# A change to a kernel

A Trainium2 kernel in raw Bass. Each change is traced through the code before it is run; then its result is given, and at the end why.

## The inputs

From the reference program:

~~~python
D_MODEL = 1024
BATCH = 1
SEQ = 256
DEPTH = 2
CONV_CH = D_MODEL // 4
CONV_WIDTH = 31
MOBA_HEADS = 4
MOBA_HEAD_DIM = D_MODEL // 16
MOBA_WIDTH = MOBA_HEADS * MOBA_HEAD_DIM
MOBA_BLOCK = 256
MOBA_TOPK = 3
MOBA_Q_CHUNK = 64
GLA_HEADS = 4
GLA_WIDTH = D_MODEL // 2
GLA_DV = GLA_WIDTH // GLA_HEADS
GLA_DK = GLA_DV // 2
GLA_GATE_RANK = 16
GLA_TAU = 16.0
GLA_CHUNK = 32
MIX_WIDTH = CONV_CH + MOBA_WIDTH + GLA_WIDTH
D_FF = 2816
FFN_CONV_WIDTH = 3
NORM_EPS = 1e-6
NEG_INF = -1e30
COL_A = 2 * CONV_CH
COL_B = 3 * MOBA_WIDTH
COL_C_Q = GLA_HEADS * GLA_DK
COL_C_K = GLA_HEADS * GLA_DK
COL_C_V = GLA_WIDTH
COL_C_G = GLA_GATE_RANK
COL_C_R = GLA_WIDTH
COL_C = COL_C_Q + COL_C_K + COL_C_V + COL_C_G + COL_C_R
IN_COLS = COL_A + COL_B + COL_C
CTX_LEN = 256
GRID_W = 64
HEAD_DIM = 64
N_HEADS = D_MODEL // HEAD_DIM
NA_HEADS = N_HEADS // 2
WA_HEADS = N_HEADS - NA_HEADS
WA_KV_HEADS = max(1, WA_HEADS // 4)
NA_KH = 8
NA_KW = 16
WA_WINDOW = 128
WA_BLOCK = 128
N_MOD = 9
def setup_inputs(seed=0):
    out = dict(first_inputs(seed))
    for name, value in second_inputs(seed + 1).items():
        if name != "x":
            out[name + "_2"] = value
    return out
def setup_inputs(seed=0):
    import zlib
    import numpy as np
    out = dict(_drawn_inputs(seed))
    spreads = {}
    factors = {'conv_b': 2.856,
     'conv_ln_b': 5.712,
     'ffn_conv_b': 2.914,
     'b_ada_2': 2.778,
     'norm_g_2': 8.0,
     'qk_norm_g_2': 8.0,
     'na_rpb_2': 8.0,
     'wa_sink_2': 8.0}
    for name, (base, spread) in spreads.items():
        noise = np.random.default_rng([zlib.crc32(name.encode()), seed]).standard_normal(out[name].shape)
        drawn = base * np.exp(spread * noise) if base else spread * noise
        out[name] = __import__('jax').numpy.asarray(drawn.astype(out[name].dtype))
    for name, factor in factors.items():
        out[name] = (out[name] * factor).astype(out[name].dtype)
    return out
~~~

## The kernel

This version passes the check below. Parts that the changes do not touch are left out, as marked.

~~~python
from contextlib import ExitStack
import numpy as np
import concourse.bass as bass
from concourse import mybir
F32 = mybir.dt.float32
F32R = mybir.dt.float32r
I32 = mybir.dt.int32
ALU = mybir.AluOpType
ACT = mybir.ActivationFunctionType
AX = mybir.AxisListType
P = 128
D = 1024
KT = D // P
SEQ = 256
CTX = 256
DEPTH = 2
# ... lines 17 to 23 left out
RING = 4
AHEAD = 3
UNIT = 1024
BURST = 2
ADA_RING = 2 * BURST
N_MOD = 9
MODS = N_MOD * KT
# ... lines 31 to 42 left out
for _l in range(DEPTH):
# ... lines 44 to 54 left out
    _col(f"b_ada{_l}", MODS)
# ... lines 56 to 61 left out
N_PAR = _n
# ... lines 63 to 67 left out
class Stage:
    def __init__(self, kind, n_units, at, l=0, N=SEQ, blk=0, which=0, m0=0, pairs=0, ffn=0, gate=None, n=0,
                 last=False):
        self.kind, self.n_units = kind, n_units
        self.l, self.N, self.blk, self.which = l, N, blk, which
        self.m0, self.pairs, self.ffn, self.gate = m0, pairs, ffn, gate
        self.n, self.last = n, last
        self.u = at["u"]
        self.tok = at["tok"]
        self.h = at["h"]
        self.rs = at["rs"]
        self.sq = at["sq"]
        self.nm = at["nm"]
        self.ia = at["ia"]
        self.hid = at["hid"]
        self.grp = at["grp"]
        self.sunk = at["sunk"]
        self.ada = at["ada"]
class Group:
    def __init__(self, i, tok, nk, q, k, v, scale=1.0, mask=None, sink=None, sinks=None, si=0, out=None, yi=0,
                 dst=None, ada=None):
        self.i, self.tok, self.nk, self.scale = i, tok, nk, scale
        self.q, self.k, self.v, self.mask = q, k, v, mask
        self.sink, self.sinks, self.si = sink, sinks, si
        self.out, self.yi, self.dst = out, yi, dst
        self.ada = ada
# ... lines 94 to 97 left out
def make_plan():
    c = dict(u=0, tok=0, h=0, rs=0, sq=0, nm=0, ia=0, hid=0, grp=0, sunk=0, ada=0)
    stages = []
    def add(kind, units=0, more=(), **kw):
        stages.append(Stage(kind, units, c, **kw))
        c["u"] += units
        for name, n in dict(more).items():
            c[name] += n
    def ffn(l, N, blk, which=0, gate=None):
# ... lines 107 to 113 stand in the diff
        n = 2 * BURST if blk == 1 or (l == 0 and which < 2) else 0
        add("norm", more=dict(tok=1, h=8, rs=1, sq=1, nm=1, ada=n), l=l, N=N, blk=blk, which=which, n=n)
# ... lines 116 to 122 stand in the diff
    add("final", more=dict(tok=1, rs=1, sq=1, ada=2 * BURST), l=0, N=SEQ, blk=1, n=2 * BURST)
    assert c["ada"] == MODS
    for l in range(DEPTH):
        last = l == DEPTH - 1
        n2 = SEQ if last else SEQ + CTX
        add("mods", l=l)
        norm(l, SEQ + CTX, 2, 0)
        ffn(l, SEQ + CTX, 2, 0, 0)
        norm(l, SEQ + CTX, 2, 1)
        add("in2", units=18, more=dict(tok=5, ia=4), l=l, last=last)
        n = 4 * 2 * 2 * (n2 // SEQ)
        add("att2", more=dict(tok=1 + 4 + 8 + n, rs=1, grp=n, sunk=n // 2, ada=0 if last else BURST * n), l=l, last=last)
        add("out", units=8, more=dict(tok=2), l=l, N=n2, blk=2, gate=1)
        norm(l, n2, 2, 2)
        ffn(l, n2, 2, 1, 2)
# ... lines 138 to 140 left out
def bcast_last(ap, n):
    return ap.unsqueeze(2).to_broadcast([ap.shape[0], ap.shape[1], n])
# ... lines 143 to 149 left out
def up_loop(eng, st, split, post):
    for j in range(4):
        split(st.u + j)
    def macro(k, more):
        for j in range(4):
            split(st.u + 4 * (1 + k) + j, more)
            post(j, st.tok + k, k + more)
    turns = (st.pairs - 1) // 2
# ... lines 158 to 164 left out
    for k in range(2 * turns, st.pairs - 1):
        macro(k, 0)
    for j in range(4):
        post(j, st.tok + st.pairs - 1, st.pairs - 1)
class Semaphores:
    def __init__(self, new):
# ... lines 171 to 177 left out
        self.ada_used = new("ada_used")
        self.evac = new("evac")
# ... lines 180 to 209 left out
        self.gate_min = new("gate_min")
# ... lines 211 to 219 left out
        self.attn_sb = new("attn_sb")
# ... lines 221 to 225 left out
        self.ln_out = new("ln_out")
        self.ln_act = new("ln_act")
        self.mix_y = new("mix_y")
# ... lines 229 to 234 left out
        self.ada_in = [new(f"ada_in{i}") for i in range(ADA_RING)]
def build_kernel(nc, xT, ctxT, wstream, adastream, par, const, imask, outT):
    with ExitStack() as ctx:
# ... lines 238 to 246 left out
        PAR = sb("PAR", [P, N_PAR])
        CON = sb("CON", [P, N_CONST])
        MASKI = sb("MASKI", [P, P], I32)
        MOD = sb("MOD", [P, DEPTH, MODS, 2])
# ... lines 251 to 264 left out
        base = (nc.sbuf_base + 31) // 32 * 32
# ... lines 266 to 278 left out
        Q = at("Q", 0, [P, 8, 512])
        KM = at("KM", 16 * K, [P, 5, 512])
# ... lines 281 to 292 left out
        HC = at("HC", 52 * K, [P, 2, HALO + SEQ])
# ... lines 294 to 309 left out
        def ps(tok):
            return psum[tok % 2]
        S = Semaphores(lambda name: ctx.enter_context(nc.semaphore(name)))
        raw_in, ada_in = S.raw_in, S.ada_in
# ... lines 314 to 316 left out
        def par1(name, i=0, rows=slice(0, P)):
            o = _par[name] + i
            return PAR[rows, o:o + 1]
        ident = con("ident", 128)
        N_LOADS = 5
        def gain_of(st, kt, half):
            if st.blk == 1:
                return par1(("mix_g", "ffn_g")[st.which] + str(st.l), kt)
            return GAIN[:, st.which, kt, half:half + 1]
        def shift_of(st, kt, half):
            return MOD[:, st.l, 3 * st.which * KT + kt, half:half + 1]
# ... lines 328 to 331 left out
        def groups1(st):
            out = []
            causal = con("causal", 512)
            for t in range(2):
                for qt in range(2):
                    out.append(Group(
                        i=st.grp + len(out), tok=st.tok + 1 + len(out), nk=SEQ, scale=0.125,
# ... lines 339 to 345 stand in the diff
            band = con("band", 512)
            bias = BT[:, :, :].rearrange("p (h e) c -> p h (e c)", e=6)
            for qt in range(2 if st.last else 4):
                for wa in range(2):
                    for t in range(4):
# ... lines 351 to 353 left out
                        g = Group(i=st.grp + n, tok=st.tok + 13 + n, yi=st.grp + n - 4 * DEPTH, nk=nk,
# ... lines 355 to 358 left out
                        if wa:
                            o = _par[f"sink{st.l}"] + 2 * t
                            g.sinks = PAR[:, o:o + 2]
                            g.sink = lambda h, o=o: PAR[:, o + h:o + h + 1]
                            g.si = st.sunk + sum(x.sink is not None for x in out)
# ... lines 364 to 368 left out
                        a = st.ada + BURST * n
                        g.ada = a if a < ADA_UNITS else None
# ... lines 371 to 376 left out
        def _(sp):
            sp.dma_start(X[:, :, 0:SEQ], xT).then_inc(S.loaded, 16)
            sp.dma_start(CON[:, :], const).then_inc(S.loaded, 16)
            sp.dma_start(PAR[:, :], par).then_inc(S.loaded, 16)
            sp.dma_start(X[:, :, SEQ:512], ctxT).then_inc(S.loaded, 16)
            sp.dma_start(MASKI[:, :], imask).then_inc(S.loaded, 16)
            def load(slot, unit, lo_needed):
                wait(sp, S.w_lo, lo_needed)
                sp.dma_start(W_raw[:, slot, :], wstream[bass.ds(unit * P, P), :]).then_inc(raw_in[slot], 16)
# ... lines 386 to 393 left out
            sp.wait_ge(S.evac, TOTAL["tok"])
# ... lines 395 to 397 left out
        def _(pool):
            for a in range(ADA_RING):
                pool.dma_start(A_raw[:, a, :], adastream[P * a:P * a + P, :]).then_inc(ada_in[a], 16)
            pool.memset(AT[:, :, :], 0.0).then_inc(S.at_zero, 1)
            with pool.Fori(1, ADA_UNITS // ADA_RING) as i:
                for j in range(ADA_RING):
                    pool.wait_ge(S.ada_used, i * ADA_RING + j - ADA_RING + 1)
                    pool.dma_start(A_raw[:, j, :], adastream[bass.ds(i * ADA_RING * P + j * P, P), :]).then_inc(ada_in[j], 16)
        @block.tensor
        def _(pe):
            def three(out, wl, wh, xl, xh, start, stop):
                pe.matmul(out, wl, xh, start=start, stop=False, skip_group_check=True)
                pe.matmul(out, wh, xl, start=False, stop=False, skip_group_check=True)
                return pe.matmul(out, wh, xh, start=False, stop=stop, skip_group_check=True)
            def open_token(tok):
                wait(pe, S.evac, tok - 1)
            def feat_unit(ub, m, tok, q, N, h_wait):
                slot = (ub) % RING
                pe.wait_ge(S.w_lo, ub + 1 + 4 * m)
                for t in range(2):
                    for k in range(4):
                        kt = 4 * (q % 2) + k
                        if h_wait is not None:
                            wait(pe, S.h_ready, h_wait(kt))
                        c = slice(256 * k + 128 * t, 256 * k + 128 * t + 128)
                        mm = three(ps(tok)[:, 2 * (q // 2) + t, 0:N], W_lo[:, slot, c], W_hi[:, slot, c],
                                   H_lo[:, kt, 0:N], H_hi[:, kt, 0:N], kt == 0, kt == KT - 1)
# ... lines 425 to 429 left out
            def token_macro(ub, tok, N, width):
                for q in range(2 * width):
                    slot = (ub + q) % RING
                    pe.wait_ge(S.w_lo, ub + q + 1)
                    for tt in range(N // P):
                        for k in range(4):
                            kt = 4 * (q % 2) + k
                            o = (q // 2) * 256
                            three_t(ps(tok)[:, tt, o:o + 256], kt, slice(P * tt, P * tt + P), slot,
# ... lines 439 to 441 left out
            def three_t(out, kt, tk, slot, w, start=None, stop=None):
                start = (kt == 0) if start is None else start
                stop = (kt == KT - 1) if stop is None else stop
                pe.matmul(out, H_lo[:, kt, tk], W_hi[:, slot, w], start=start, stop=False, skip_group_check=True)
                pe.matmul(out, H_hi[:, kt, tk], W_lo[:, slot, w], start=False, stop=False, skip_group_check=True)
                product.last = pe.matmul(out, H_hi[:, kt, tk], W_hi[:, slot, w], start=False, stop=stop,
# ... lines 448 to 460 stand in the diff
                    for i, b in enumerate(blocks):
                        mm = pe.matmul(ps(tok)[:, 0, width * c:width * c + width], b, rhs,
                                       start=(i == 0), stop=(i == len(blocks) - 1), skip_group_check=True)
                mm.then_inc(S.stats, 1)
            def spread(tok, st_rs, outs):
                pe.wait_ge(S.rstd, st_rs + 1)
                for out, src, rep in outs:
                    if rep == P:
                        mm = pe.transpose(out, src.to_broadcast([P, P]), ident)
                    for h in range(2 if rep == 64 else 0):
                        mm = pe.matmul(out[64 * h:64 * h + 64], src[:, h:h + 1].to_broadcast([P, 64]), ident,
                                       start=True, stop=True, skip_group_check=True)
                return mm
            def norm(st):
# ... lines 475 to 488 stand in the diff
                feat_macro(st.u, 0, tok, SEQ, hw)
                feat_macro(st.u + 4, 0, tok + 1, SEQ)
# ... lines 491 to 494 left out
                for kt in range(KT):
                    c = slice(P * kt, P * kt + P)
                    mm = three(ps(tok + 2)[:, 2, 0:SEQ], W_lo[:, ub % RING, c], W_hi[:, ub % RING, c],
                               H_lo[:, kt, 0:SEQ], H_hi[:, kt, 0:SEQ], kt == 0, kt == KT - 1)
# ... lines 499 to 503 left out
            def scores(g):
                open_token(g.tok)
                for h in range(2):
                    b = slice(64 * h, 64 * h + 64)
                    mm = pe.matmul(ps(g.tok)[:, h, 0:g.nk], g.q[b], g.k[b], start=True, stop=True,
                                   skip_group_check=True)
                mm.then_inc(S.scores, 1)
            def probs_t(g):
                pe.wait_ge(S.probs, g.i + 1)
                for h in range(2):
                    for kb in range(g.nk // P):
                        mm = pe.transpose(ps(g.tok)[:, 2 + h, P * kb:P * kb + P],
                                          PR[:, g.i % 2, h, P * kb:P * kb + P], ident)
# ... lines 517 to 524 stand in the diff
                        mm = pe.matmul(ps(g.tok)[64 * h:64 * h + 64, 0, 0:P], g.v(h, kb),
# ... lines 526 to 531 stand in the diff
                    probs_t(g)
                    if i + 1 < len(gs):
                        scores(gs[i + 1])
                    weighted(g)
            def att1(st):
                l, tok = st.l, st.tok
                open_token(tok)
                pe.wait_ge(S.evac, tok)
                for t in range(2):
                    o = _par[f"gate_w{l}"] + P * t
# ... lines 542 to 547 stand in the diff
                pe.wait_ge(S.gla_in, l + 1)
                for tt in range(2):
                    for t in range(2):
# ... lines 551 to 553 left out
                for tt in range(2):
                    for pair in range(2):
                        for par_ in range(2):
# ... lines 557 to 559 left out
                            mm = pe.matmul(ps(tok)[:, 1 + par_, c:c + P], KG[b, pair, tk], QG[b, pair, tk],
                                           start=True, stop=True, skip_group_check=True)
# ... lines 562 to 565 left out
                for c in range(NCH - 1):
                    r = slice(CHUNK * (c % 4), CHUNK * (c % 4) + CHUNK)
                    for h in range(4):
                        o = (c // 4) * 256 + (h // 2) * 128
                        mm = pe.matmul(ps(tok)[64 * (h % 2):64 * (h % 2) + 64, c % 4, o:o + P],
# ... lines 571 to 576 stand in the diff
                pe.wait_ge(S.state, 16 * (l + 1))
                for h in range(4):
                    b = slice(64 * (h % 2), 64 * (h % 2) + 64)
                    for tt in range(2):
                        o = (h // 2) * SEQ + tt * P
                        pe.matmul(ps(tok)[:, h % 2, o:o + P], VG[:, tt, P * h:P * h + P],
                                  AT[:, 4 * (h % 2) + 2 * tt + h // 2, :], start=True, stop=False,
                                  skip_group_check=True)
                        for c in range(4 * tt, 4 * tt + 4):
# ... lines 586 to 588 left out
                            mm = pe.matmul(ps(tok)[:, h % 2, o2:o2 + CHUNK], ST[b, c, h // 2, :],
                                           QG[b, h // 2, CHUNK * c:CHUNK * c + CHUNK], start=False,
                                           stop=(c == 4 * tt + 3), skip_group_check=True)
                mm.then_inc(S.gla_o, 1)
                tok += 1
                open_token(tok)
                pe.wait_ge(S.tap, 2 * TAPS * (l + 1))
                for t in range(2):
# ... lines 597 to 605 stand in the diff
                tok += 1
                open_token(tok)
# ... lines 608 to 613 stand in the diff
                mm.then_inc(S.rstd_b, 1)
                tok += 1
                open_token(tok)
# ... lines 617 to 622 stand in the diff
                mm.then_inc(S.rstd_b, 1)
            def out_proj(st):
                wait(pe, S.h_ready, st.h)
                pe.wait_ge(S.evac, st.tok)
                for m in range(2):
                    feat_macro(st.u + 4 * m, 0, st.tok + m, st.N)
            def up(st):
                hw = lambda kt: st.h - 8 + kt + 1
# ... lines 631 to 644 stand in the diff
                    with pe.Fori(0, rest // 2) as i:
                        for b in range(2):
                            macro(st.tok + 1 + b, st.u + 4 * (1 + b), 2 * i, st.tok + b + 2 * i)
# ... lines 648 to 651 left out
                for m in range(1 + 2 * (rest // 2), st.pairs):
                    macro(st.tok + m, st.u + 4 * m, 0, st.tok + m - 1)
            def down(st):
                for hf in range(2):
                    tok = st.tok + hf
                    open_token(tok)
                    for j in range(st.pairs):
                        u = st.u + hf * st.pairs + j
                        pe.wait_ge(S.w_lo, u + 1)
                        pe.wait_ge(S.hid_ready, st.hid - st.pairs + j + 1)
                        for k in range(2):
                            for t in range(4):
                                c = slice(512 * k + P * t, 512 * k + P * t + P)
                                x = slice((2 * j + k) * st.N, (2 * j + k + 1) * st.N)
                                mm = three(ps(tok)[:, t, 0:st.N], W_lo[:, u % RING, c], W_hi[:, u % RING, c],
                                           HID_lo[:, x], HID_hi[:, x], j + k == 0, j == st.pairs - 1 and k == 1)
                        mm.then_inc(S.units_done, 1)
            def in2(st):
# ... lines 670 to 678 left out
                for q in range(2):
                    u = st.u + 16 + q
                    pe.wait_ge(S.w_lo, u + 1)
                    for k in range(4):
                        kt = 4 * q + k
                        c = slice(256 * k, 256 * k + P)
                        three(ps(tok)[:, 0, :], W_lo[:, u % RING, c], W_hi[:, u % RING, c],
                              H_lo[:, kt, :], H_hi[:, kt, :], kt == 0, kt == KT - 1)
# ... lines 687 to 692 left out
            def att2(st):
# ... lines 694 to 699 left out
                pe.wait_ge(S.rstd, st.rs + 1)
# ... lines 701 to 732 left out
        def _(act):
# ... lines 734 to 742 left out
            def rstd0(rs, n):
                act.wait_ge(S.var, rs + 1)
                act.activation(L_[:, 0:n], V_[:, 0:n], ACT.Ln).then_inc(S.log_var, 1)
                act.wait_ge(S.log_var, rs + 1)
                act.activation(R0[:, 0:n], L_[:, 0:n], ACT.Exp, scale=-0.5).then_inc(S.rstd0, 1)
            def norm(st):
                N = st.N
                wait(act, S.evac, st.tok)
# ... lines 751 to 807 left out
            def att1(st):
# ... lines 809 to 826 left out
                act.wait_ge(S.evac, st.tok + 5)
                act.activation(SQA[:, 2:4, :], OM[:, :, :], ACT.Square).then_inc(S.squared, 1)
                rstd0(st.rs + 1, 8)
                act.wait_ge(S.evac, st.tok + 8)
                act.activation(SQA[:, 4:8, :], OG[:, :, :], ACT.Square).then_inc(S.squared, 1)
                rstd0(st.rs + 2, 8)
                act.wait_ge(S.ln_out, l + 1)
# ... lines 834 to 838 left out
                act.wait_ge(S.mix_y, 2 * l + 1)
                act.activation(H_hi[:, 2:4, 0:SEQ], Y[:, 2:4, :], ACT.Copy).then_inc(S.mix_hi, 1)
                act.wait_ge(S.mix_y, 2 * l + 2)
# ... lines 842 to 845 left out
            def up(st):
                N = st.N
                if st.blk == 1:
                    def post(j, t, m):
# ... lines 850 to 857 left out
                        if j == 1:
                            act.wait_ge(S.evac, st.tok + 1 + m)
                            act.activation(SG[:, 0:2 * SEQ], U[:, 0:2, :].rearrange("p a b -> p (a b)"), ACT.Silu)\
                               .then_inc(S.silued, 1)
                        if j == 2:
                            act.wait_ge(S.hid_f32, st.hid + m + 1)
                            act.activation(HID_hi[:, bass.ds(512 * m, 512)], HF[:, 0:512], ACT.Copy)\
                               .then_inc(S.hid_hi, 1)
                else:
                    def post(j, t, m):
# ... lines 868 to 871 left out
                        if j == 2:
                            act.wait_ge(S.evac, st.tok + 1 + m)
                            act.activation(HID_hi[:, bass.ds(2 * N * m, 2 * N)], HF[:, 0:2 * N], ACT.Copy)\
# ... lines 875 to 891 left out
            def att2(st):
                rstd0(st.rs, 2 * len(qk_cols(st)))
                groups(groups2(st))
            table = dict(norm=norm, final=norm, in1=in1, att1=att1, out=plain, down=plain, up=up, in2=in2, att2=att2)
            act.wait_ge(S.loaded, 16 * N_LOADS)
            c = _par["cond"]
            act.activation(SC[:, :, :].rearrange("p a b -> p (a b)"), PAR[:, c:c + 16], ACT.Silu)\
# ... lines 899 to 905 left out
        def _(dve):
# ... lines 907 to 918 left out
            def rstd(rs, src, n, size, eps):
                dve.wait_ge(S.stats, rs + 1)
                dve.tensor_scalar(V_[:, 0:n], src, 1.0 / size, eps, ALU.mult, ALU.add).then_inc(S.var, 1)
                dve.wait_ge(S.rstd0, rs + 1)
                step(dve.scalar_tensor_tensor(T_[:, 0:n], R0[:, 0:n], -0.5, R0[:, 0:n], ALU.mult, ALU.mult))
                step(dve.tensor_tensor(T_[:, 0:n], T_[:, 0:n], V_[:, 0:n], ALU.mult))
                dve.scalar_tensor_tensor(RS[:, 0:n], T_[:, 0:n], 1.5, R0[:, 0:n], ALU.add, ALU.mult)\
                   .then_inc(S.rstd, 1)
# ... lines 927 to 944 stand in the diff
                    dve.wait_ge(S.gain_ready, st.l + 1)
                rstd(st.rs, ps(tok)[:, 0, 0:N // P], N // P, D, EPS)
                dve.wait_ge(S.rstd_b, st.sq + 1)
                wait(dve, S.evac, st.tok)
                if st.kind == "final":
                    for kt in range(KT):
# ... lines 951 to 954 left out
                for kt in range(KT):
# ... lines 956 to 960 left out
                if not st.n:
                    release(S.scaled, 8 * st.nm + 8)
                for kt in range(KT):
                    dve.wait_ge(S.h_hi, 8 * st.nm + kt + 1)
                    for hf in halves(N):
                        c = slice(SEQ * hf, SEQ * hf + SEQ)
                        if st.blk == 1:
                            a = dve.tensor_tensor(H_lo[:, kt, c], TMP[:, kt, c], H_hi[:, kt, c].bitcast(F32),
                                                  ALU.subtract)
                        else:
                            a = dve.scalar_tensor_tensor(H_lo[:, kt, c], TMP[:, kt, c], shift_of(st, kt, hf),
                                                         H_hi[:, kt, c].bitcast(F32), ALU.add, ALU.subtract)
# ... lines 973 to 976 left out
            def maxima(g):
# ... lines 978 to 980 left out
                if g.mask is not None:
                    w = g.mask.shape[2]
                    step(dve.tensor_tensor(ps(g.tok)[:, 0:2, 0:w], ps(g.tok)[:, 0:2, 0:w], g.mask, ALU.add))
                if g.sink is None and g.scale == 1.0:
                    dve.tensor_reduce(NM[:, b, :], sc, AX.X, ALU.max, negate=True).then_inc(S.negmax, 1)
                else:
                    step(dve.tensor_reduce(NM[:, b, :], sc, AX.X, ALU.max, negate=True))
                    if g.sink is None:
# ... lines 989 to 992 left out
            def normalise(g):
                dve.wait_ge(S.probs_exp, g.i + 1)
                b = g.i % 2
                if g.sink is not None:
                    dve.wait_ge(S.sink_exp, g.si + 1)
                    step(dve.tensor_tensor(SM[:, b, :], SM[:, b, :], ES[:, b, :], ALU.add))
# ... lines 999 to 1002 left out
            def result(g):
                if g.out is None:
                    dve.wait_ge(S.pv, g.i + 1)
                    a = dve.tensor_copy(g.dst, ps(g.tok)[:, 0, 0:P])
                else:
# ... lines 1008 to 1014 stand in the diff
                maxima(gs[0])
                if extra:
# ... lines 1017 to 1026 left out
            def in1(st):
# ... lines 1028 to 1030 left out
                def tap():
# ... lines 1032 to 1036 left out
                    src = HC[:, t, k:k + SEQ]
                    if k == 0:
                        dve.tensor_scalar(AC[:, t, :], src, w, par1(f"conv_b{l}", t), ALU.mult, ALU.add)\
                           .then_inc(S.tap, 1)
                    else:
                        dve.wait_ge(S.tap, t0 + n - 1)
                        dve.scalar_tensor_tensor(AC[:, t, :], src, w, AC[:, t, :], ALU.mult, ALU.add)\
                           .then_inc(S.tap, 1)
                for j in range(st.n_units + 1):
                    if j < st.n_units:
                        split(u + j)
                    if j == 4:
# ... lines 1049 to 1051 left out
                        dve.tensor_tensor(HC[:, :, HALO:HALO + SEQ], ps(tok)[:, 0:2, 0:SEQ], SGM[:, :, :], ALU.mult)\
                           .then_inc(S.evac, 1)
                        dve.wait_ge(S.evac, tok + 1)
                    if j == 8:
                        done(u + 8)
                        dve.tensor_copy(Q[:, 0:2, 0:SEQ], ps(tok + 1)[:, 0:2, 0:SEQ])
                        dve.tensor_copy(KM[:, 0:2, 0:SEQ], ps(tok + 1)[:, 2:4, 0:SEQ]).then_inc(S.evac, 1)
                    if j == 11:
                        done(u + 11)
                        dve.tensor_copy(V[:, 0:2, 0:SEQ], ps(tok + 2)[:, 0:2, 0:SEQ])
                        dve.tensor_copy(GG[0:16, :], ps(tok + 2)[0:16, 2, 0:SEQ]).then_inc(S.evac, 1)
                    if j == 15:
                        done(u + 15)
                        dve.tensor_copy(QG[:, :, :], ps(tok + 3)[:, 0:2, 0:SEQ])
                        dve.tensor_copy(KG[:, :, :], ps(tok + 3)[:, 2:4, 0:SEQ]).then_inc(S.evac, 1)
                    if j == 19:
                        done(u + 19)
                        dve.tensor_copy(VG[:, :, :], ps(tok + 4)[:, 0:2, :]).then_inc(S.evac, 1)
# ... lines 1070 to 1074 left out
                release(S.in_act, st.ia + 1)
            def att1(st):
                l, tok = st.l, st.tok
                dve.wait_ge(S.evac, tok)
                dve.wait_ge(S.gate_abs, 2 * (l + 1))
                lg = ps(tok)[:, 0, :].rearrange("p (t n) -> p t n", t=2)
# ... lines 1081 to 1087 stand in the diff
                    for t in range(2):
                        a = dve.tensor_tensor_scan(GS[:, t, :], con("reset", 256), LA[:, t, :], 0.0, ALU.mult, ALU.add)
                    step(a)
# ... lines 1091 to 1105 left out
                dve.wait_ge(S.attnT, l + 1)
                dve.wait_ge(S.at_zero, 1)
                for par_ in range(2):
# ... lines 1109 to 1115 stand in the diff
                    dve.memset(ST[:, 0, pair, :], 0.0).then_inc(S.state, 1)
                for c in range(NCH - 1):
                    for pair in range(2):
                        ds = ps(tok)[:, c % 4, (c // 4) * 256 + pair * 128:(c // 4) * 256 + pair * 128 + P]
                        dve.wait_ge(S.state, 16 * l + 2 * c + pair + 1)
# ... lines 1121 to 1126 stand in the diff
                dve.tensor_copy(OG[:, 0:2, :], ps(tok)[:, 0, :].rearrange("p (t n) -> p t n", t=2))
                dve.tensor_copy(OG[:, 2:4, :], ps(tok)[:, 1, :].rearrange("p (t n) -> p t n", t=2))\
                   .then_inc(S.evac, 1)
# ... lines 1130 to 1133 left out
                rstd(st.rs, ps(tok)[:, 0, 0:2], 2, 2 * P, LN_EPS)
                dve.wait_ge(S.rstd_b, st.sq + 1)
                for t in range(2):
# ... lines 1137 to 1143 stand in the diff
                for t in range(2):
# ... lines 1145 to 1151 stand in the diff
                for i, h in enumerate((0, 2, 1, 3)):
# ... lines 1153 to 1159 stand in the diff
                a.then_inc(S.mix_y, 1)
                for i, (a_, b_, n) in enumerate(((0, 2, 2), (2, 4, 2), (4, 8, 4))):
                    dve.wait_ge(S.mix_hi, 3 * l + i + 1)
# ... lines 1163 to 1165 left out
            def update(st, tok, m, end):
                done(end)
                dve.wait_ge(S.evac, tok)
                if st.blk == 1:
                    dve.tensor_tensor(X[:, 4 * m:4 * m + 4, 0:SEQ], ps(tok)[:, :, 0:SEQ],
                                      X[:, 4 * m:4 * m + 4, 0:SEQ], ALU.add).then_inc(S.evac, 1)
                else:
                    for t in range(4):
                        for hf in halves(st.N):
                            c = slice(SEQ * hf, SEQ * hf + SEQ)
                            a = dve.scalar_tensor_tensor(X[:, 4 * m + t, c], ps(tok)[:, t, c],
                                                         GATE[:, st.gate, 4 * m + t, hf:hf + 1],
                                                         X[:, 4 * m + t, c], ALU.mult, ALU.add)
                    a.then_inc(S.evac, 1)
# ... lines 1180 to 1185 left out
            def down(st):
                n = st.pairs
# ... lines 1188 to 1192 left out
            def up(st):
                N = st.N
                if st.blk == 1:
                    def post(j, t, m):
                        if j == 0:
                            o = _par[f"ffn_conv{st.l}"]
                            for k in (1, 2):
                                for b in range(4):
                                    if k == 1:
                                        dve.wait_ge(S.biased, 4 * (st.hid) + 4 * m + b + 1)
                                    else:
                                        dve.wait_ge(S.conv1, 4 * (st.hid) + 4 * m + b + 1)
                                    c = o + 4 * b + 16 * m + 2 - k
                                    a = dve.scalar_tensor_tensor(U[:, b, k:SEQ], ps(t)[:, b, 0:SEQ - k],
# ... lines 1207 to 1214 stand in the diff
                                              ALU.mult).then_inc(S.hid_f32, 1)
                        if j == 3:
                            dve.wait_ge(S.hid_hi, st.hid + m + 1)
                            c = bass.ds(512 * m, 512)
                            dve.tensor_tensor(HID_lo[:, c], HF[:, 0:512], HID_hi.bitcast(F32)[:, c], ALU.subtract)\
                               .then_inc(S.hid_ready, 1)
                else:
                    def post(j, t, m):
                        if j == 1:
                            dve.wait_ge(S.silued, st.hid + m + 1)
                            wait(dve, S.hid_ready, st.hid + m)
                            dve.tensor_tensor(HF[:, 0:2 * N].rearrange("p (a b) -> p a b", a=2),
                                              SG[:, 0:2 * N].rearrange("p (a b) -> p a b", a=2),
                                              ps(t)[:, 2:4, 0:N], ALU.mult).then_inc(S.evac, 1)
                        if j == 3:
                            dve.wait_ge(S.hid_hi, st.hid + m + 1)
                            c = bass.ds(2 * N * m, 2 * N)
# ... lines 1232 to 1234 left out
            def mods(st):
                l = st.l
                dve.wait_ge(S.evac, st.tok)
                m9 = MOD[:, l, :, :].rearrange("p (j k) b -> p j k b", j=N_MOD)
                for w in range(3):
                    o = _par[f"norm_g{l}"] + 8 * w
                    g = bcast_last(PAR[:, o:o + 8], 2)
                    step(dve.tensor_scalar(GAIN[:, w, :, :], m9[:, 3 * w + 1, :, :], 1.0, None, ALU.add))
# ... lines 1243 to 1246 left out
            def in2(st):
                u, tok = st.u, st.tok
                nq = SEQ if st.last else 512
                for j in range(st.n_units + 1):
                    if j < st.n_units:
                        split(u + j)
                    if j in (4, 8, 12):
                        dve.wait_ge(S.in_act, st.ia + j // 4)
                        m = j // 4 - 1
                        dst = (Q[:, 0:4, 0:nq], Q[:, 4:8, 0:nq], KM[:, 0:4, :])[m]
                        dve.tensor_copy(dst, ps(tok + m)[:, :, 0:(nq if m < 2 else 512)]).then_inc(S.evac, 1)
                    if j == 16:
                        done(u + 16)
                        dve.tensor_copy(V[:, :, 0:512], ps(tok + 3)[:, :, :]).then_inc(S.evac, 1)
                    if j == 18:
                        dve.wait_ge(S.in_act, st.ia + 4)
                        dve.tensor_copy(KM[:, 4, :], ps(tok + 4)[:, 0, :])
                        dve.tensor_copy(V[:, :, 512:640], ps(tok + 4)[:, 1, :].rearrange("p (t n) -> p t n", t=4))\
                           .then_inc(S.evac, 1)
            def att2(st):
# ... lines 1267 to 1269 left out
                dve.wait_ge(S.evac, tok)
                rstd(st.rs, ps(tok)[:, 0, 0:n], n, 64, EPS)
                release(S.rstd, st.rs + 1)
                for b, (dst, gi, scale, w) in enumerate(((Q[:, 0:4, 0:nq], 0, 0.125, nq), (Q[:, 4:8, 0:nq], 2, 0.125, nq),
# ... lines 1274 to 1281 left out
                    dve.scalar_tensor_tensor(dst, dst, gcol, ps(tok + 1 + b)[:, 0:k, 0:w], ALU.mult, ALU.mult)\
                       .then_inc(S.evac, 1)
                    dve.wait_ge(S.evac, tok + 2 + b)
# ... lines 1285 to 1292 left out
                dve.tensor_tensor(KM[:, 4, 0:SEQ], KM[:, 4, 0:SEQ], ROT[:, 4, :], ALU.add).then_inc(S.roped, 1)
                tok += 5
                o = _par["c_colmask"]
                for b in range(8):
                    dve.wait_ge(S.bias_ps, 8 * l + b + 1)
                    src = ps(tok + b)[:, 0, 0:384].rearrange("p (c n) -> p n c", n=48)
                    dve.tensor_tensor(BT[:, :, 8 * b:8 * b + 8], src, bcast_mid(CON[:, o + 8 * b:o + 8 * b + 8], 48),
                                      ALU.add).then_inc(S.evac, 1)
                dve.wait_ge(S.evac, tok + 8)
# ... lines 1302 to 1353 left out
        for n, src in (("conv_b", "conv_b"), ("ln_g", "conv_ln_g"), ("ln_b", "conv_ln_b"), ("moba_g", "moba_out_g"),
                       ("gate_b", "gla_gate_b"), ("gla_g", "gla_out_g")):
# ... lines 1356 to 1383 left out
    for st in PLAN:
# ... lines 1385 to 1437 left out
~~~

## The check

Each version is built for the chip and then run in the instruction-level simulator with its race detector on. The run must end, and the outputs must be finite and agree with the reference within bounds. A version can fail by a data race, a semaphore race, a deadlock, NaN or inf, wrong values, a read of memory that it has not written, or a refusal by the build. The simulator fills memory that was never written with NaN and refuses most reads of bytes that still belong to an earlier tile.

## Change 1, to the kernel above

~~~diff
--- before.py
+++ after.py
@@ -107,7 +107,7 @@
         groups = [PAIRS] if N == SEQ else [6, 5]
         m0 = 0
         for g in groups:
-            add("up", units=4 * g, more=dict(tok=g, hid=g, ada=BURST * g if blk == 1 else 0), l=l, N=N, blk=blk, m0=m0, pairs=g, ffn=which)
+            add("up", units=4 * g, more=dict(tok=g, hid=g), l=l, N=N, blk=blk, m0=m0, pairs=g, ffn=which)
             add("down", units=2 * g, more=dict(tok=2), l=l, N=N, blk=blk, m0=m0, pairs=g, gate=gate, ffn=which)
             m0 += g
     def norm(l, N, blk, which):
@@ -116,7 +116,7 @@
     for l in range(DEPTH):
         norm(l, SEQ, 1, 0)
         add("in1", units=23, more=dict(tok=6, ia=1), l=l)
-        add("att1", more=dict(tok=11, h=8, rs=3, sq=3, grp=4, ada=2 * BURST), l=l)
+        add("att1", more=dict(tok=11, h=8, rs=3, sq=3, grp=4, ada=13 * BURST), l=l)
         add("out", units=8, more=dict(tok=2), l=l, N=SEQ, blk=1)
         norm(l, SEQ, 1, 1)
         ffn(l, SEQ, 1)
@@ -339,7 +339,7 @@
                         q=Q[:, t, P * qt:P * qt + P], k=KM[:, t, 0:SEQ],
                         v=lambda h, kb, t=t: V[:, kb, 64 * (2 * t + h):64 * (2 * t + h) + 64],
                         mask=bcast_mid(causal[:, SEQ * qt:SEQ * qt + SEQ], 2), dst=OM[:, t, P * qt:P * qt + P],
-                        ada=st.ada + BURST * len(out) if len(out) < 2 else None))
+                        ada=st.ada + BURST * (1 + len(out))))
             return out
         def groups2(st):
             out = []
@@ -448,13 +448,13 @@
                                          skip_group_check=True)
             def last_of_unit():
                 product.last.then_inc(S.units_done, 1)
-            def ada_burst(out, a, m=0, start=True):
-                for j in range(BURST):
+            def ada_burst(out, a, n=BURST):
+                for j in range(n):
                     slot = (a + j) % ADA_RING
-                    pe.wait_ge(ada_in[slot], 16 * (a // ADA_RING + 1) + 8 * m)
+                    pe.wait_ge(ada_in[slot], 16 * ((a + j) // ADA_RING + 1))
                     for kt in range(KT):
                         mm = pe.matmul(out[:, 2 * j:2 * j + 2], A_raw[:, slot, P * kt:P * kt + P], SC[:, kt, :],
-                                       start=start and kt == 0, stop=kt == KT - 1, skip_group_check=True)
+                                       start=(kt == 0), stop=(kt == KT - 1), skip_group_check=True)
                     mm.then_inc(S.ada_used, 1)
             def stats(tok, cols, rhs, width):
                 for c, blocks in enumerate(cols):
@@ -475,14 +475,16 @@
                 tok = st.tok
                 tts = st.N // P
                 open_token(tok)
+                if st.n:
+                    ada_burst(ps(tok)[:, 2, :], st.ada)
                 pe.wait_ge(S.squared, st.sq + 1)
                 stats(tok, [[SQ[:, kt, P * tt:P * tt + P] for kt in range(KT)] for tt in range(tts)],
                       con("ones", 1), 1)
+                if st.n:
+                    ada_burst(ps(tok)[:, 3, :], st.ada + BURST)
                 mm = spread(tok, st.rs, [(ps(tok)[:, 1, P * tt:P * tt + P], RS[:, tt:tt + 1], P)
                                          for tt in range(tts)])
                 mm.then_inc(S.rstd_b, 1)
-                for b in range(0, st.n, BURST):
-                    ada_burst(ps(tok)[:, 2, 2 * b:], st.ada + b)
             def in1(st):
                 tok = st.tok
                 hw = lambda kt: st.h - 8 + kt + 1
@@ -517,8 +519,6 @@
                 mm.then_inc(S.probsT, 1)
             def weighted(g):
                 pe.wait_ge(S.probsT_sb, g.i + 1)
-                if g.ada is not None:
-                    ada_burst(ps(g.tok)[:, 2, :], g.ada)
                 for h in range(2):
                     n = g.nk // P
                     for kb in range(n):
@@ -526,6 +526,8 @@
                                        PTS[:, g.i % 2, h, P * kb:P * kb + P], start=(kb == 0), stop=(kb == n - 1),
                                        skip_group_check=True)
                 mm.then_inc(S.pv, 1)
+                if g.ada is not None:
+                    ada_burst(ps(g.tok)[:, 2, :], g.ada)
             def groups(gs):
                 scores(gs[0])
                 for i, g in enumerate(gs):
@@ -542,6 +544,7 @@
                     mm = pe.matmul(ps(tok)[:, 0, SEQ * t:SEQ * t + SEQ], PAR[0:16, o:o + P], GG[0:16, :],
                                    start=True, stop=True, skip_group_check=True)
                 mm.then_inc(S.gate_logits, 1)
+                ada_burst(ps(tok)[:, 1, :], st.ada)
                 groups(groups1(st))
                 tok += 5
                 open_token(tok)
@@ -571,6 +574,7 @@
                                        KDT[r, c // 4, 64 * h:64 * h + 64], VG[r, c // 4, P * h:P * h + P],
                                        start=True, stop=True, skip_group_check=True)
                 mm.then_inc(S.d_state, 1)
+                ada_burst(ps(tok - 1)[:, 3, :], st.ada + 5 * BURST, 2 * BURST)
                 tok += 1
                 open_token(tok)
                 pe.wait_ge(S.attn_sb, l + 1)
@@ -597,9 +601,11 @@
                     mm = pe.matmul(ps(tok)[:, 2, 0:SEQ], con("mean256", 128), AC[:, t, :], start=(t == 0),
                                    stop=(t == 1), skip_group_check=True)
                 mm.then_inc(S.mu, 1)
+                ada_burst(ps(tok)[:, 3, :], st.ada + 7 * BURST)
                 pe.wait_ge(S.squared, st.sq + 1)
                 stats(tok, [[SQA[:, t, P * tt:P * tt + P] for t in range(2)] for tt in range(2)],
                       con("ones", 1), 1)
+                ada_burst(ps(tok)[:, 3, 2 * BURST:], st.ada + 8 * BURST)
                 mm = spread(tok, st.rs, [(ps(tok)[:, 1, P * tt:P * tt + P], RS[:, tt:tt + 1], P)
                                          for tt in range(2)])
                 mm.then_inc(S.rstd_b, 1)
@@ -608,6 +614,7 @@
                 pe.wait_ge(S.squared, st.sq + 2)
                 stats(tok, [[SQA[:, 2 + t, P * tt:P * tt + P]] for t in range(2) for tt in range(2)],
                       con("two", 2), 2)
+                ada_burst(ps(tok)[:, 3, :], st.ada + 9 * BURST, 2 * BURST)
                 mm = spread(tok, st.rs + 1, [(ps(tok)[:, 1, SEQ * t + P * tt:SEQ * t + P * tt + P],
                                               RS[:, 4 * t + 2 * tt:4 * t + 2 * tt + 2], 64)
                                              for t in range(2) for tt in range(2)])
@@ -617,6 +624,7 @@
                 pe.wait_ge(S.squared, st.sq + 3)
                 stats(tok, [[SQA[:, 4 + t, P * tt:P * tt + P]] for t in range(4) for tt in range(2)],
                       con("ones", 1), 1)
+                ada_burst(ps(tok)[:, 3, :], st.ada + 11 * BURST, 2 * BURST)
                 mm = spread(tok, st.rs + 2, [(ps(tok)[:, 1 + t // 2, SEQ * (t % 2) + P * tt:SEQ * (t % 2) + P * tt + P],
                                               RS[:, 2 * t + tt:2 * t + tt + 1], P)
                                              for t in range(4) for tt in range(2)])
@@ -631,14 +639,9 @@
                 def macro(m_tok, ub, m, evac_base):
                     wait(pe, S.evac, evac_base)
                     for q in range(4):
-                        burst(m_tok, q, m)
                         feat_unit(ub + q, m, m_tok, q, st.N, None)
-                def burst(tok, q, m):
-                    if q == 3 and st.blk == 1:
-                        ada_burst(ps(tok)[:, 3, SEQ:SEQ + 2 * BURST], st.ada + BURST * (tok - st.tok), m, start=False)
                 open_token(st.tok)
                 for q in range(4):
-                    burst(st.tok, q, 0)
                     feat_unit(st.u + q, 0, st.tok, q, st.N, hw if q < 2 else None)
                 rest = st.pairs - 1
                 if rest // 2 > 1:
@@ -927,18 +930,17 @@
             def release(sem, value):
                 dve.wait_ge(sem, value)
                 dve.sem_inc(S.evac, 1)
-            def modulation(src, a, m=0):
+            def modulation(src, a, n=BURST):
+                dve.wait_ge(S.ada_used, a + n)
                 l, t = divmod(a, MODS)
+                assert t + n <= MODS
                 o = _par[f"b_ada{l}"] + t
-                dst = MOD[:, l, bass.ds(t + BURST * m, BURST), :]
-                return dve.tensor_tensor(dst, src.rearrange("p (a b) -> p a b", b=2),
-                                         bcast_last(PAR[:, bass.ds(o + BURST * m, BURST)], 2), ALU.add)
+                return dve.tensor_tensor(MOD[:, l, t:t + n, :], src[:, 0:2 * n].rearrange("p (a b) -> p a b", b=2),
+                                         bcast_last(PAR[:, o:o + n], 2), ALU.add)
             def bursts(st):
-                for b in range(0, st.n, BURST):
-                    dve.wait_ge(S.ada_used, st.ada + st.n)
-                    a = modulation(ps(st.tok)[:, 2, 2 * b:2 * b + 2 * BURST], st.ada + b)
                 if st.n:
-                    a.then_inc(S.evac, 1)
+                    modulation(ps(st.tok)[:, 2, :], st.ada)
+                    modulation(ps(st.tok)[:, 3, :], st.ada + BURST).then_inc(S.evac, 1)
             def norm(st):
                 N, tok = st.N, st.tok
                 if st.blk == 2:
@@ -1008,7 +1010,7 @@
                     dve.wait_ge(S.y_hi, g.yi + 1)
                     a = dve.tensor_tensor(H_lo[g.out], ps(g.tok)[:, 0, 0:P], H_hi[g.out].bitcast(F32), ALU.subtract)
                 if g.ada is not None:
-                    a = modulation(ps(g.tok)[:, 2, 0:2 * BURST], g.ada)
+                    a = modulation(ps(g.tok)[:, 2, :], g.ada)
                 a.then_inc(S.evac, 1)
             def groups(gs, extra=()):
                 extra = list(extra)
@@ -1081,7 +1083,7 @@
                 for t in range(2):
                     b = par1(f"gate_b{l}", t)
                     dve.tensor_scalar(LA[:, t, :], lg[:, t, :], b, 0.0, ALU.add, ALU.min).then_inc(S.gate_min, 1)
-                release(S.gate_min, 2 * (l + 1))
+                modulation(ps(tok)[:, 1, :], st.ada).then_inc(S.evac, 1)
                 def cumulate():
                     dve.wait_ge(S.gate_l, l + 1)
                     step(dve.tensor_tensor(LA[:, :, :], LA[:, :, :], EN[:, :, :], ALU.subtract))
@@ -1109,7 +1111,6 @@
                     a = dve.copy_predicated(AT[:, 4 * par_:4 * par_ + 4, :], bcast_mid(MASKI[:, :], 4),
                                             ps(tok)[:, 1 + par_, :].rearrange("p (t n) -> p t n", t=4))
                 a.then_inc(S.attn_sb, 1)
-                release(S.attn_sb, l + 1)
                 tok += 1
                 dve.wait_ge(S.d_state, l + 1)
                 for pair in range(2):
@@ -1121,6 +1122,8 @@
                         e = CHUNK * c + CHUNK - 1
                         dve.scalar_tensor_tensor(ST[:, c + 1, pair, :], ST[:, c, pair, :], EG[:, pair, e:e + 1], ds,
                                                  ALU.mult, ALU.add).then_inc(S.state, 1)
+                modulation(ps(tok - 1)[:, 3, :], st.ada + 5 * BURST, 2 * BURST).then_inc(S.evac, 1)
+                dve.wait_ge(S.evac, tok)
                 release(S.state, 16 * (l + 1))
                 tok += 1
                 dve.wait_ge(S.gla_o, l + 1)
@@ -1137,7 +1140,7 @@
                     a = dve.scalar_tensor_tensor(TMPA[:, t, :], AC[:, t, :], par1(f"ln_g{l}", t),
                                                  ps(tok)[:, 1, 0:SEQ], ALU.mult, ALU.mult)
                 a.then_inc(S.ln_out, 1)
-                release(S.ln_out, l + 1)
+                modulation(ps(tok)[:, 3, :], st.ada + 7 * BURST, 2 * BURST).then_inc(S.evac, 1)
                 tok += 1
                 rstd(st.rs + 1, ps(tok)[:, 0, 0:8], 8, 64, EPS)
                 dve.wait_ge(S.rstd_b, st.sq + 2)
@@ -1145,7 +1148,7 @@
                     a = dve.scalar_tensor_tensor(Y[:, 2 + t, :], OM[:, t, :], par1(f"moba_g{l}", t),
                                                  ps(tok)[:, 1, SEQ * t:SEQ * t + SEQ], ALU.mult, ALU.mult)
                 a.then_inc(S.mix_y, 1)
-                release(S.mix_y, 2 * l + 1)
+                modulation(ps(tok)[:, 3, :], st.ada + 9 * BURST, 2 * BURST).then_inc(S.evac, 1)
                 tok += 1
                 rstd(st.rs + 2, ps(tok)[:, 0, 0:8], 8, P, EPS)
                 dve.wait_ge(S.rstd_b, st.sq + 3)
@@ -1153,7 +1156,7 @@
                     a = dve.scalar_tensor_tensor(OG[:, i, :], OG[:, i, :], par1(f"gla_g{l}", h),
                                                  ps(tok)[:, 1 + i // 2, SEQ * (i % 2):SEQ * (i % 2) + SEQ],
                                                  ALU.mult, ALU.mult)
-                a.then_inc(S.evac, 1)
+                modulation(ps(tok)[:, 3, :], st.ada + 11 * BURST, 2 * BURST).then_inc(S.evac, 1)
                 dve.wait_ge(S.evac, tok + 1)
                 for i, h in enumerate((0, 2, 1, 3)):
                     a = dve.tensor_tensor(Y[:, 4 + h, :], OG[:, i, :], SR[:, h, :], ALU.mult)
@@ -1207,8 +1210,7 @@
                                                                  PAR[:, bass.ds(c, 1)], U[:, b, k:SEQ], ALU.mult, ALU.add)
                                     if k == 1:
                                         a.then_inc(S.conv1, 1)
-                            base = st.ada + BURST * (t - st.tok)
-                            modulation(ps(t)[:, 3, SEQ:SEQ + 2 * BURST], base, m - (t - st.tok)).then_inc(S.evac, 1)
+                            a.then_inc(S.evac, 1)
                         if j == 2:
                             dve.wait_ge(S.silued, st.hid + m + 1)
                             dve.tensor_tensor(HF[:, 0:512], SG[:, 0:512], U[:, 2:4, :].rearrange("p a b -> p (a b)"),
~~~

### Trace

1. The hunks in order.
- Plan: `up` loses its `ada`; `att1` goes from `2 * BURST` to `13 * BURST`.
- groups1: all four groups get `st.ada + BURST * (1 + len(out))`.
- ada_burst: gains `n`, loses `m` and the caller's `start`; the wait becomes `16 * ((a + j) // ADA_RING + 1)`.
- PE norm: bursts move to bank 2 before `squared` and bank 3 after stats.
- weighted: the burst (bank 2) moves behind the `pv` increment.
- PE att1: new bursts after gate logits (bank 1), after d_state (bank 3 of `ps(tok - 1)`), and in the last three tokens (bank 3).
- PE up: bursts gone.
- DVE: `modulation` waits `ada_used` itself; `bursts` reads banks 2 and 3; in att1 five evac increments move onto modulations, and a `dve.wait_ge(S.evac, tok)` is added; in `up`, evac moves to the last conv instruction.

2. Does the plan still add up to `assert c["ada"] == MODS`, with MODS = 72? Per layer: norm 4, att1 26, norm 4, giving 34. Two layers give 68, and final adds 4: 72. Starts: layer 0 norm 0, att1 4, norm 30; layer 1 norm 34, att1 38, norm 64; final 68. The assertion holds.

3. Are the 26 units of att1 each taken once and in order? The offsets are gate 0-1; groups 2-3, 4-5, 6-7, 8-9; d_state 10-13; conv 14-15 and 16-17; moba 18-21; gla 22-25. PE program order is the same, so the `ada_used` count equals the unit index. `assert t + n <= MODS` is nearest at final: 70 + 2 = 72. In block 2 the units run 72-79 in two norms and 80-143 in att2, so the last is t = 70, n = 2. No overrun.

4. Ring of four, with unaligned starts. Layer 0 d_state begins at a = 14 with n = 4: slots 2, 3, 0, 1 and waits 64, 64, 80, 80. The pool loads unit 16 (i=4, j=0) after `ada_used` >= 13, so unit 12 has been consumed; that happens at offset 8, in the fourth group. Unit 17 needs 14, also met by then. The first trip, a = 0, waits 16 on slots 0 and 1; the last, a = 142, waits 16*36 on slots 2 and 3. Each slot has one DMA in flight, because its reload waits for that slot's `ada_used`, so 16 per load means landed data. No cycle either: the pool waits only on earlier PE bursts.

5. The norm burst now runs before `pe.wait_ge(S.squared, ...)`. Who wrote SC before this? ACT's first computation is the Silu into SC, with a continued line that is left out, and the PE's entry code is left out too. The old order had `rstd` in front of the burst, which proved SC complete; the new order does not. Whether the PE waits directly for the Silu cannot be read here. Nothing printed shows an unordered read, but this is the weakest place.

6. PSUM in norm: stats use bank 0, spread uses bank 1 (at most 512 columns), bursts use banks 2 and 3 of a buffer opened by `open_token`. Each burst starts a unit at `kt == 0`; the second unit's start clears bits only, and the first unit is already finished, so its data stays, as the Trainium skill's PSUM page says. DVE waits a + 2, then a + 4. Both bursts are issued before `spread` waits for `rstd`, so DVE cannot starve.

7. weighted: bank 2 held transposed probabilities. The PE has waited `probsT_sb` before the weighted matmuls, so bank 2 is free. DVE may read bank 0 after `pv` while the PE writes bank 2: different banks. `modulation` then waits `ada_used`. `scores(gs[i + 1])` precedes `weighted(g)`, so DVE's next maxima is not held back by the burst.

8. Gate token: matmuls fill bank 0 and the burst takes bank 1. `release(S.gate_min, ...)` disappears, and with it DVE's wait on its own LA writes. Could `cumulate` read LA unordered? It waits `gate_l`, which need not imply gate_min. In the groups, `maxima(gs[0])` runs before extras and has `step(...)` on a mask add and a reduce, later DVE instructions; ScalarE and VectorE queues are strict FIFO, and the code's scan loop likewise steps only its last instruction. If `cumulate` is an extra, which its form suggests though the call is left out, LA is covered. Evac rises after both LA instructions, since modulation follows them.

9. Tokens 5 and 6 (offsets from st.tok). Token 6 opens on evac >= st.tok + 5, which does not need token 5. After d_state the PE writes bank 3 of token 5's buffer; attn used banks 1 and 2, while the transposes' destination is left out, though d_state itself consumes their copy. Token 7 opens on evac >= st.tok + 6, now provided by modulation after the state loop. That loop needs only d_state, and its `ada_used` wait needs the burst issued before `open_token`. No cycle.

10. Could `release(S.state, ...)`, a sequencer increment, overtake modulation's completion increment? `dve.wait_ge(S.evac, tok)` with tok = st.tok + 6 closes this: modulation brings evac to exactly st.tok + 6, then release makes st.tok + 7.

11. Tokens 8 to 10. Conv uses banks 0, 1, 2; moba banks 0, 1; gla banks 0, 1, 2. Bank 3 is free in all. Conv's second burst starts at column 4, units 16 and 17, and the reader takes columns 0:8 with n = 4 after `ada_used` >= st.ada + 18. Removed waits on `ln_out` and `mix_y`: TMPA goes to ACT through `ln_out`, and Y reaches DVE's subtraction through `mix_hi`, which follows `mix_y`. For OG, `dve.wait_ge(S.evac, tok + 1)` stands on a modulation that follows the OG writes.

12. Up: the final `a` is k = 2, b = 3, with no earlier increment attached, so evac sits on the last read of `ps(t)`. ACT's bias reads precede it through `biased`. Nothing else printed refers to `burst`, `m` or `start=`.

13. Modulation's operands: one PSUM source, one SBUF broadcast, SBUF output, all fp32; legal for VectorE. `mods` waits evac of every earlier token, so MOD is complete.

14. As far as the lines are printed, counts, banks, evac order and waits close, except the SC ordering at the first norm. That is the riskiest new access; the Silu carries a continued line, plausibly an increment, and the PE is the only printed reader. The next riskiest, the mixed evac increments, is closed by `dve.wait_ge(S.evac, tok)`. The forecast is a pass, with a data race on SC as the residual risk.

Verdict before the run: it passes the check (chance of passing: 85 in 100).

### Result

The version passed the check.

## Why change 1 passed

A near version failed with a semaphore race:

~~~text
SemaphoreRace: PE (I-1097) waits for semaphore $108 evac >= 13, which can be met by DVE (I-16810) (incremented it to 13) and also by DVE (I-16812) (incremented it to 14): on hardware the wait may pass after either.
~~~

From that version to this one:

~~~diff
--- before.py
+++ after.py
@@ -1124,4 +1124,5 @@
                                                  ALU.mult, ALU.add).then_inc(S.state, 1)
                 modulation(ps(tok - 1)[:, 3, :], st.ada + 5 * BURST, 2 * BURST).then_inc(S.evac, 1)
+                dve.wait_ge(S.evac, tok)
                 release(S.state, 16 * (l + 1))
                 tok += 1
~~~

The place most easily broken is the pair of `evac` increments after the state loop. The change drops `release(S.attn_sb, l + 1)` and hangs that token's increment on `modulation(ps(tok - 1)[:, 3, :], ...)`, where it fires when that Vector instruction completes. The next increment is `release(S.state, 16 * (l + 1))`: a wait on `state`, then `dve.sem_inc`. That wait proves the state loop, not the modulation. The Trainium skill's PSUM page says a sequencer instruction waits only for earlier ones to be dispatched, so `sem_inc` may land first.

In layer 0 `st.tok` is 7, so `tok` there is 13. The modulation should make 13 and the release 14. The PE's `open_token(14)` waits for 13. The near version's message names that wait, and two DVE increments, to 13 and to 14; likely these are the modulation and the release. The only differing line, `dve.wait_ge(S.evac, tok)`, holds the release until the modulation's increment has arrived, so only one increment can meet the wait.

In the earlier kernel both increments were releases, issued in order by one sequencer, each behind its own wait. The deciding rule, that increments with no order between them must not both be able to meet one wait, comes from the message.

On a chip. No chip run of this version is shown, and a pass in the simulator leaves that open.

The trace in hindsight. The forecast was right. Step 10 decided it: it asked whether the release could overtake the modulation's increment and closed this with `dve.wait_ge(S.evac, tok)`, at `st.tok + 6`, which is 13 in layer 0, the value in the message. Step 14 ranked the SC ordering above this pair; the pass settles that doubt for the checker, though the PE's entry code and the Silu's continued line are left out, and "plausibly an increment" was a guess. Step 8 rested on an unprinted call of `cumulate`, and step 9 on the unprinted destination of the transposes; the run showed no fault from either.

To carry over. When a semaphore's increment moves from a sequencer `sem_inc` to a compute instruction's completion, check that the next `sem_inc` on that semaphore is ordered after the completion, or after each wait that the completion is meant to meet; a wait on some other semaphore serves only if it proves one of these.
